# A change to a kernel

A Trainium2 kernel in raw Bass. Each change is traced through the code before it is run; then its result is given, and at the end why.

## The inputs

From the reference program:

~~~python
D_MODEL = 1024
BATCH = 1
SEQ = 256
DEPTH = 1
N_MEM = 256
EPS = 1e-6
GLA_HEADS = 4
GLA_DK = D_MODEL // 16
GLA_DV = D_MODEL // 8
GLA_RANK = 16
GLA_GATE_NORMALIZER = 16.0
GLA_CHUNK = 64
MOBA_HEADS = 4
MOBA_DH = D_MODEL // 16
MOBA_BLOCK = 256
MOBA_TOPK = 3
MOBA_QBLOCK = 128
MEM_HEADS = 4
MEM_DH = D_MODEL // 16
GLA_QK_W = GLA_HEADS * GLA_DK
GLA_V_W = GLA_HEADS * GLA_DV
MOBA_W = MOBA_HEADS * MOBA_DH
MEM_W = MEM_HEADS * MEM_DH
D_MIX = GLA_V_W + MOBA_W + MEM_W
IN_SPLITS = (GLA_QK_W, GLA_QK_W, GLA_V_W, GLA_V_W, GLA_RANK, MOBA_W, MOBA_W, MOBA_W, MEM_W)
D_IN = sum(IN_SPLITS)
N_GROUPS = 4
EXPERTS_PER_GROUP = 8
N_EXPERTS = N_GROUPS * EXPERTS_PER_GROUP
MOE_TOPK = 2
MOE_FF = D_MODEL // 2
MOE_BLOCK = 128
DEPTH_2 = 2
N_MIXERS = 2
N_ATTN_LAYERS = (DEPTH_2 + 1) // 2
N_SSM_LAYERS = DEPTH_2 // 2
HEAD_DIM = 64
N_HEADS = D_MODEL // (2 * HEAD_DIM)
Q_BLOCK = 128
REL_BUCKETS = 32
REL_MAX_DIST = 128
GROUP_CH = 16
GROUPS = D_MODEL // GROUP_CH
SSM_STATE = 64
def setup_inputs(seed=0):
    out = dict(first_inputs(seed))
    for name, value in second_inputs(seed + 1).items():
        if name != "x":
            out[name + "_2"] = value
    return out
def setup_inputs(seed=0):
    import zlib
    import numpy as np
    out = dict(_drawn_inputs(seed))
    spreads = {}
    factors = {'mem_norm_g': 8.0,
     'gla_out_norm_g': 22.44,
     'moba_q_norm_g': 31.181,
     'moba_k_norm_g': 27.407,
     'mem_q_norm_g': 8.0,
     'mem_k_norm_g': 8.0,
     'b_router_group': 51.615,
     'b_router_expert': 24.718,
     'ssm_lam_re_2': 200.0,
     'ssm_c_re_2': 123.528,
     'ssm_c_im_2': 124.536,
     'ssm_b_glu_2': 64.0,
     'b_gla_gk': 3.259,
     'ffn_norm_g': 7.601,
     'attn_subln_g_2': 43.768,
     'ssm_lam_im_2': 33.328,
     'ssm_log_dt_2': 37.248,
     'ssm_b_re_2': 45.736,
     'ssm_b_im_2': 45.584,
     'norm_g_2': 8.0,
     'attn_lam_2': 8.0,
     'rel_bias_2': 5.897,
     'ple_w_gate_2': 3.753}
    for name, (base, spread) in spreads.items():
        noise = np.random.default_rng([zlib.crc32(name.encode()), seed]).standard_normal(out[name].shape)
        drawn = base * np.exp(spread * noise) if base else spread * noise
        out[name] = jnp.asarray(drawn.astype(out[name].dtype))
    for name, factor in factors.items():
        out[name] = (out[name] * factor).astype(out[name].dtype)
    return out
~~~

## The kernel

This version passes the check below. Parts that the changes do not touch are left out, as marked.

~~~python
from contextlib import ExitStack
import math
import numpy as np
import concourse.bass as bass
from concourse import mybir
F32 = mybir.dt.float32
U32 = mybir.dt.uint32
I32 = mybir.dt.int32
F32R = mybir.dt.float32r
ALU = mybir.AluOpType
ACT = mybir.ActivationFunctionType
AX = mybir.AxisListType
T = 256
D = 1024
NSLOT = 7
SCR = 20500
UNIT = 3072
NEXP = 32
CAP = 64
FF_TILES = 22
NEG = -1e30
MAGIC = 12582912.0
TWO_PI = 2.0 * math.pi
SMALL = [
    ("attn_g", 8), ("mem_g", 8), ("ffn_g", 8), ("b_gk", 2), ("gla_g", 1), ("mbq_g", 1), ("mbk_g", 1),
    ("mq_g", 1), ("mk_g", 1), ("norm_g", 128), ("subln_g", 1), ("lam_re", 32), ("lam_im", 32),
    ("log_dt", 32), ("ssm_d", 8), ("b_glu", 16), ("lamv", 256), ("rbias", 36), ("w_r", 288),
    ("w_gk", 256), ("relb", 16),
]
CONST = [
    ("ident", 128), ("anti", 128), ("onesD", 128), ("onesB", 128), ("ones128", 128), ("mask", 128), ("tiew", 8),
    ("eps", 1), ("zero", 1), ("halfpi", 1), ("scanm", 256), ("tvec", 256), ("bucket", 512), ("cut", 512),
    ("before", 128), ("ones", 128),
]
def columns(table):
    at, out = 0, {}
    for name, n in table:
        out[name] = (at, at + n)
        at += n
    return out, at
SCOL, NSC = columns(SMALL)
CCOL, NCC = columns(CONST)
class Eng:
    def __init__(self, name, sem):
        self.name, self.sem, self.n, self.q, self.seen = name, sem, 0, [], {}
    def wait(self, *toks):
        for t in toks:
            if t is None:
                continue
            sem, v = t
            if self.seen.get(id(sem), 0) >= v:
                continue
            self.seen[id(sem)] = v
            self.q.append(lambda e, sem=sem, v=v: e.wait_ge(sem, v))
    def do(self, fn, *toks, inc=True):
        self.wait(*toks)
        if inc:
            self.n += 1
            self.q.append(lambda e: fn(e).then_inc(self.sem, 1))
            return (self.sem, self.n)
        self.q.append(fn)
        return None
    def enter(self, sem):
        self.saved = (self.sem, self.n, self.q, self.seen)
        self.sem, self.n, self.q, self.seen = sem, 0, [], {}
    def leave(self, flag):
        part = self.q
        self.sem, self.n, self.q, self.seen = self.saved
        def body(e):
            v = e.value_load(flag)
            with e.If(v != 0):
                for f in part:
                    f(e)
        self.q.append(body)
    @property
    def last(self):
        return (self.sem, self.n) if self.n else None
def program(nc, A, out, stage):
    with ExitStack() as ctx, ExitStack() as ctx_areas:
        def sb(name, shape, dt=F32):
            return ctx.enter_context(nc.sbuf_tensor(name, shape, dt))
        def sem(name):
            return ctx.enter_context(nc.semaphore(name))
        pe, act, dve, pool = (Eng(n, sem("s_" + n)) for n in ("pe", "act", "dve", "pool"))
        ring = sb("ring", [128, NSLOT, UNIT])
        s_ring = [sem(f"s_ring{i}") for i in range(NSLOT)]
        xT = sb("xT", [128, 8, T])
        hT = sb("hT", [128, 8, T])
        sq = sb("sq", [128, 8, T])
        small = sb("small", [128, NSC])
        cst = sb("cst", [128, NCC])
        rstd = sb("rstd", [128, 2, 2 * T])
        flag = sb("flag", [1, 1], I32)
        area = {"n": 0}
        def part(kind):
            if "ctx" in area:
                area["ctx"].close()
            c = area["ctx"] = ctx_areas.enter_context(ExitStack())
            area["n"] += 1
            n = area["n"]
            get = lambda name, shape, dt: c.enter_context(nc.sbuf_tensor(f"{name}{n}", shape, dt))
            if kind == "scr":
                area["scr"] = get("scr", [128, SCR], F32)
            else:
                for name, shape in (("gu", [128, 2, 2, 2048]), ("dn", [128, 3, 2, 1024]), ("hx", [128, 2, 8, T]),
                                    ("hh", [128, 2, 2, T])):
                    area[name] = get(name, shape, F32R)
        acc = ctx.enter_context(nc.psum_tensor("acc", [128, 4, 512], F32))
        wkt = [ctx.enter_context(nc.psum_tensor(f"wk{i}", [128, 512], F32)) for i in range(4)]
        def sm(name, a=0, b=None):
            s, e = SCOL[name]
            return small[:, s + a:(e if b is None else s + b)]
        def cs(name, a=0, b=None):
            s, e = CCOL[name]
            return cst[:, s + a:(e if b is None else s + b)]
        units = []
        released = {}
        branch = {}
        s_ringb = [sem(f"s_ringb{i}") for i in range(NSLOT)]
        def unit(src, ncols):
            n = len(units)
            units.append((src, ncols))
            if branch.get("on"):
                s = (n + branch["at"]) % NSLOT
                return n, ring[:, s, 0:ncols], (s_ringb[s], 16 * (n // NSLOT + 1))
            s = n % NSLOT
            return n, ring[:, s, 0:ncols], (s_ring[s], 16 * (n // NSLOT + 1))
        def release(n, tok):
            released[n] = tok
        def chunk(src):
            n, w, t = unit(src, 2048)
            return n, w.rearrange("p (k n) -> p k n", k=8), t
        loads = []
        def load(dst, src, *toks):
            s = sem(f"s_ld{len(loads)}")
            loads.append(s)
            act.wait(*toks)
            act.q.append(lambda e: e.dma_start(dst, src).then_inc(s, 16))
            return (s, 16)
        wk_free = [None] * 4
        wk_at = [0]
        wk_n = [4]
        def bank():
            i = wk_at[0] % wk_n[0]
            wk_at[0] += 1
            free = wk_free[i]
            assert free != "busy"
            wk_free[i] = "busy"
            return i, wkt[i], free
        acc_free = [None]
        def mm(out_, lhsT, rhs, start, stop, *toks, inc=False, skip=False):
            return pe.do(lambda e: e.matmul(out_, lhsT, rhs, start=start, stop=stop, skip_group_check=skip),
                         *toks, inc=inc)
        def tr(out_, in_, *toks, inc=False):
            return pe.do(lambda e: e.transpose(out_, in_, cs("ident")), *toks, inc=inc)
        def A_(out_, in_, func, *toks, **kw):
            return act.do(lambda e: e.activation(out_, in_, func, **kw), *toks, act.last)
        def tt(out_, a, b, op, *toks, eng=None):
            g = eng or dve
            return g.do(lambda e: e.tensor_tensor(out_, a, b, op), *toks, g.last)
        def ts(out_, a, s1, s2, op0, op1, *toks, eng=None):
            g = eng or dve
            if s2 is None:
                return g.do(lambda e: e.tensor_scalar(out_, a, s1, None, op0), *toks, g.last)
            return g.do(lambda e: e.tensor_scalar(out_, a, s1, s2, op0, op1), *toks, g.last)
        def stt(out_, a, s, b, op0, op1, *toks):
            return dve.do(lambda e: e.scalar_tensor_tensor(out=out_, in0=a, scalar=s, in1=b, op0=op0, op1=op1),
                          *toks, dve.last)
        def cp(out_, a, *toks):
            return dve.do(lambda e: e.tensor_copy(out_, a), *toks, dve.last)
        def memset(out_, v, *toks, eng=None):
            g = eng or dve
            return g.do(lambda e: e.memset(out_, v), *toks, g.last)
        def recip(out_, a, *toks):
            return dve.do(lambda e: e.reciprocal(out_, a), *toks, dve.last)
        def red(out_, a, op, *toks, negate=False, axis=AX.X):
            return dve.do(lambda e: e.tensor_reduce(out_, a, axis, op, negate=negate), *toks, dve.last)
        def fence(kind=None):
            if kind:
                part(kind)
            last = [g.last for g in (pe, act, dve, pool)]
            for g in (pe, act, dve, pool):
                g.wait(*last)
        MUL, ADD, SUB, MAX, MIN = ALU.mult, ALU.add, ALU.subtract, ALU.max, ALU.min
        t_x = load(xT[:, :, :], A["xT"].rearrange("(k p) t -> p k t", p=128))
        t_cst = load(cst[:, :], A["cst"])
        t_sm = load(small[:, :], A["small"])
        for g in (pe, act, dve, pool):
            g.wait(t_cst, t_sm)
        dve.wait(t_x)
        def bc(ap, n):
            return ap.rearrange("p (o t) -> p o t", o=1).broadcast_to([128, n, ap.shape[-1]])
        rs_free = [None, None]
        rs_at = [0]
        def stat(src, ones, ntile, groups, *toks):
            r = rs_at[0] % 2
            rs_at[0] += 1
            t = A_(sq[:, 0:ntile, :], src, ACT.Square, *toks, pe.last)
            i, b, free = bank()
            n = len(groups)
            for gi, grp in enumerate(groups):
                for k in grp:
                    tok = mm(b[:, gi * T:(gi + 1) * T], ones, sq[:, k, :], k == grp[0], k == grp[-1],
                             t, free, inc=True if k == grp[-1] else False)
            t = A_(rstd[:, r, 0:n * T], b[:, 0:n * T], ACT.Sqrt, tok, rs_free[r], bias=cs("eps"))
            wk_free[i] = t
            t = recip(rstd[:, r, 0:n * T], rstd[:, r, 0:n * T], t)
            return [rstd[:, r, g * T:(g + 1) * T] for g in range(n)], t, r
        def norm_in(dst, src, g, *toks):
            rs, t, r = stat(src[:, :, :], cs("onesD"), 8, [list(range(8))], dve.last, *toks)
            for k in range(8):
                t2 = stt(dst[:, k, :], src[:, k, :], g[:, k:k + 1], rs[0], MUL, MUL, t, pe.last)
            rs_free[r] = t2
            return t2
        def norm_add(src, g, *toks, half=False):
            i, b, free = bank()
            if half:
                ts(g, g, 0.5, None, MUL, None)
            for k in range(8):
                t = A_(sq[:, k, :], src[:, k, :], ACT.Square, *toks, pe.last)
                tok = mm(b[:, 0:T], cs("onesD"), sq[:, k, :], k == 0, k == 7, t, free, inc=(k == 7))
            r = rs_at[0] % 2
            rs_at[0] += 1
            t = A_(rstd[:, r, 0:T], b[:, 0:T], ACT.Sqrt, tok, rs_free[r], bias=cs("eps"))
            wk_free[i] = t
            t = recip(rstd[:, r, 0:T], rstd[:, r, 0:T], t)
            out_ = []
            for k in range(8):
                stt(sq[:, k, :], src[:, k, :], g[:, k:k + 1], rstd[:, r, 0:T], MUL, MUL, tok)
                out_.append(tt(xT[:, k, :], xT[:, k, :], sq[:, k, :], ADD))
            acc_free[0] = dve.last
            rs_free[r] = dve.last
            return out_
        def acc_tile(k):
            return acc[:, k // 2, (k % 2) * T:(k % 2 + 1) * T]
        acc3 = acc[:, :, :].rearrange("p b (h t) -> p (b h) t", t=T)
        def lin_fm(lhs, nk, rhs, ntiles, evac, *toks):
            for i0 in range(0, ntiles, 2):
                n = min(2, ntiles - i0)
                i, b, free = bank()
                for j in range(n):
                    for k in range(nk):
                        tok = mm(b[:, j * T:(j + 1) * T], lhs(k, i0 + j), rhs(k), k == 0, k == nk - 1,
                                 *toks, free, inc=(k == nk - 1 and j == n - 1))
                wk_free[i] = evac(i0, n, b, tok)
        def lin_acc(nk, lhs, rhs, *toks, k0=True, k1=True, tiles=range(8)):
            for k in range(nk):
                for d in tiles:
                    tok = mm(acc_tile(d), lhs(k, d), rhs(k), k0 and k == 0 and d % 2 == 0,
                             k1 and k == nk - 1, *toks, acc_free[0], inc=(k == nk - 1 and d == tiles[-1]), skip=True)
            return tok
        gb_free = {"s": [None] * 3, "h": [None] * 3}
        def glu(src, nunits, rhs, gsil, ghid, scale=None, *toks):
            pend = []
            state = {"last": None}
            def down(f, h, th, un, w, last):
                for d in range(8):
                    off = 2048 + d * 128
                    tok = mm(acc_tile(d), w[:, off:off + 128], h, f == 0 and d % 2 == 0, last,
                             th, acc_free[0], inc=(d == 7), skip=True)
                gb_free["h"][f % 3] = tok
                release(un, tok)
                state["last"] = tok
            for f in range(nunits):
# ... lines 265 to 276 left out
                if scale is not None:
                    row, tr_ = scale(f)
                    t2 = tt(h, h, row, MUL, tr_)
                pend.append((f, h, t2, un, w, f == nunits - 1))
                if len(pend) > 1:
                    down(*pend.pop(0))
            down(*pend.pop(0))
            return state["last"]
        def project(src, x, *toks):
            for c in range(4):
                un, wo, tw = chunk(src[c])
                tok = lin_acc(8, lambda k, d: wo[:, k, (d % 2) * 128:(d % 2 + 1) * 128], lambda k: x[:, k, :],
                              tw, *toks, tiles=range(2 * c, 2 * c + 2))
                release(un, tok)
            return tok
        class Scr:
            def __init__(self):
                self.at = 0
            def get(self, *shape):
                n = int(np.prod(shape))
                ap = area["scr"][:, self.at:self.at + n]
                self.at += n
                assert self.at <= SCR, self.at
                if len(shape) == 2:
                    ap = ap.rearrange("p (a b) -> p a b", a=shape[0])
                elif len(shape) == 3:
                    ap = ap.rearrange("p (a b c) -> p a b c", a=shape[0], b=shape[1])
                return ap
        def softmax_rows(S, st, *toks, src=None):
            src = S if src is None else src
            t = red(st[:, 0, :], src, MAX, *toks, negate=True)
            for q in range(2):
                t = A_(S[:, q, :], src[:, q, :], ACT.Exp, t, bias=st[:, 0, q:q + 1], accum_out=st[:, 1, q:q + 1])
            return recip(st[:, 2, :], st[:, 1, :], t)
        def transpose_p(P, pT, *toks, free_pT=None):
            i, b, free = bank()
            for kt in range(2):
                for q in range(2):
                    t = tr(b[:, kt * T + q * 128:kt * T + (q + 1) * 128], P[:, q, kt * 128:(kt + 1) * 128],
                           *toks, free, inc=(kt == 1 and q == 1))
            t2 = A_(pT, b[:, :].rearrange("p (a b) -> p a b", a=2), ACT.Copy, t, free_pT)
            wk_free[i] = t2
            return t, t2
# ... lines 320 to 381 left out
        def q_evac(i0, n, b, tok):
            for j in range(2):
                for o in range(2):
                    p = slice(64 * o, 64 * o + 64)
                    t = stt(qz[p, 2 * j + o, :], b[p, j * T:(j + 1) * T], 0.125, expP[p, j, :], MUL, MUL, tok, t_n, z0)
            return t
        def k_evac(i0, n, b, tok):
            b3 = b[:, :].rearrange("p (a t) -> p a t", a=2)
            tt(kinv, b3, expN, MUL, tok, t_n)
            return tt(kendT, b3, expE, MUL, t_e)
# ... lines 392 to 452 left out
            def r_evac(i0, n, b, tok):
                return A_(rsil[:, 2 * c:2 * c + 2, :], b[:, :].rearrange("p (a t) -> p a t", a=2), ACT.Silu, tok)
# ... lines 455 to 473 left out
            def ev(i0, n, b, tok):
                b3 = b[:, :].rearrange("p (a t) -> p a t", a=2)
                rs, t, r = stat(b3, cs("onesB"), 2, [[0], [1]], tok)
                for j in range(2):
                    if dst_f is not None:
                        t2 = stt(dst_f[:, j, :], b3[:, j, :], sm(gname), rs[j], MUL, MUL, t)
                    else:
                        for o in range(2):
                            p = slice(64 * o, 64 * o + 64)
                            t2 = stt(dst_z[p, 2 * j + o, :], b3[p, j, :], sm(gname)[p, :], rs[j][p, :], MUL, MUL, t, z)
                rs_free[r] = t2
                return t2
# ... lines 486 to 538 left out
        def finish(src=xT):
            s = sem("s_fin")
            act.wait(dve.last, act.last)
            act.q.append(lambda e: e.dma_start(out.rearrange("(k p) t -> p k t", p=128), src[:, :, :]).then_inc(s, 16))
            act.q.append(lambda e: e.wait_ge(s, 16))
        def emit():
            block = ctx.enter_context(nc.Block())
# ... lines 546 to 564 left out
            def play(g):
                def body(e):
                    for f in g.q:
                        f(e)
                return body
# ... lines 570 to 583 left out
        L = S2.get(2, 36)
        R = S2.get(2, 96)
# ... lines 586 to 599 left out
        def onehot(dst, src, mx, n):
            tt(dst, src, mx.broadcast_to([128, 2, n]), ALU.is_ge)
            tw_ = cs("tiew").rearrange("p (o t) -> p o t", o=1)[:, :, 0:n].broadcast_to([128, 2, n])
            tt(dst, dst, tw_, MUL)
            m = R[:, :, 95:96]
            red(m, dst, MAX)
            return tt(dst, dst, m.broadcast_to([128, 2, n]), ALU.is_equal)
# ... lines 607 to 642 left out
        M = S2.get(2, 32)
# ... lines 644 to 647 left out
        SG = [S2.get(2, 128) for _ in range(2)]
        G = [S2.get(T) for _ in range(2)]
# ... lines 650 to 663 left out
        rank = b[:, 0:64].rearrange("p (a n) -> p a n", a=2)
        ts(late, rank, float(CAP), None, ALU.is_ge, None, tok)
        tt(late, late, comb, MUL)
        red(mx[:, 0:1], b[:, 64:96], MAX)
        t_fl = ts(flag[:, :], mx[0:1, 0:1], float(CAP), None, ALU.is_gt, None)
        ts(posm, rank, 1.0, None, ADD, None)
        wk_free[i] = dve.last
# ... lines 671 to 682 left out
        NP = NEXP // 2
        it64 = cs("tvec", 0, 64).rearrange("p (a b t) -> p a b t", a=1, b=1).broadcast_to([128, 2, 2, 64])
        t_sg, t_G, t_X, t_Yp, t_ysm, f_X, f_Y, f_ysm, f_sg, f_G = {}, {}, {}, {}, {}, {}, {}, {}, {}, {}
        def choose(p):
            x = p % 2
            v = posm[:, :, 2 * p:2 * p + 2].rearrange("p a (b o) -> p a b o", o=1).broadcast_to([128, 2, 2, 64])
            c = comb[:, :, 2 * p:2 * p + 2].rearrange("p a (b o) -> p a b o", o=1).broadcast_to([128, 2, 2, 64])
            tt(Sel[x], v, it64, ALU.is_equal, f_sg.get(p - 2), t_pos)
            if CAP < 64:
                tt(Sel[x][:, :, :, CAP:], Sel[x][:, :, :, CAP:], Sel[x][:, :, :, CAP:], SUB)
            t_sg[p] = tt(SG[x].rearrange("p a (b t) -> p a b t", b=2), Sel[x], c, MUL)
        def gather(p):
# ... lines 695 to 712 left out
        def turn(p):
            x = p % 2
            for hf in range(2):
                i, b, free = bank()
                for k in range(4):
                    tok = tr(b[:, k * 128:(k + 1) * 128], Yp[x][:, 4 * hf + k, :], t_Yp[p], free, inc=(k == 3))
                t = A_(ysm[x][:, hf * 512:(hf + 1) * 512], b[:, :], ACT.Copy, tok, f_ysm.get(p - 2))
                wk_free[i] = t
            t_ysm[p] = t
            f_Y[p] = tok
        def combine(p):
            x = p % 2
            for d in range(8):
                tok = mm(acc_tile(d), ysm[x][:, d * 128:(d + 1) * 128], G[x], p == 0 and d % 2 == 0, p == NP - 1,
                         t_ysm[p], t_G[p], acc_free[0], inc=(d == 7), skip=True)
            f_ysm[p] = f_G[p] = tok
            return tok
# ... lines 730 to 747 left out
        for f in range(4 * NEXP):
# ... lines 749 to 761 left out
            wk_free[i] = s_free[f % 3] = t2
            pend.append((f, un, w, t2))
            if len(pend) > 1:
                moe_down(*pend.pop(0))
# ... lines 766 to 784 left out
        before = [g.last for g in engines]
        for g in engines:
            g.wait(t_fl)
        for g in engines:
            g.enter(sem("s_b" + g.name))
            g.wait(*before)
        wk_free[:] = [None] * 4
# ... lines 792 to 801 left out
        def expert_row(f):
            e_ = f // 4
            if e_ not in row:
                i, b, free = bank()
                tok = mm(b[:, 0:T], sel[0:32, e_, :], combT[0:32, :], True, True, t_cT, free, inc=True)
                t = A_(cb[:, e_ % 2, :], b[:, 0:T], ACT.Copy, tok, cb_free[e_ % 2])
                wk_free[i] = t
                row[e_] = t
            if f % 4 == 3:
                cb_free[e_ % 2] = (dve.sem, dve.n + 1)
            return cb[:, e_ % 2, :], row[e_]
        main_units, main_released = list(units), dict(released)
# ... lines 814 to 832 left out
        def ffn(i, j, xtok):
            fence("ffn")
            GU, DN, HX, HH = (area[n] for n in ("gu", "dn", "hx", "hh"))
            a = (i * 8 + 4 * j) * 8
            g = sm("norm_g", a, a + 8)
            NF = FF_TILES
# ... lines 839 to 842 left out
            def split_gu(f):
                wt[f] = un, w, tw = unit(A["u_ffn"][(2 * i + j) * FF_TILES + f], UNIT)
                hi, lo = GU[:, f % 2, 0, :], GU[:, f % 2, 1, :]
                t = A_(hi, w[:, 0:2048], ACT.Copy, tw, f_gu.get(f - 2))
                t_gu[f] = tt(lo, w[:, 0:2048], hi.bitcast(F32), SUB, t)
            def split_dn(f):
                un, w, tw = wt[f]
                hi, lo = DN[:, f % 3, 0, :], DN[:, f % 3, 1, :]
                t = A_(hi, w[:, 2048:3072], ACT.Copy, tw, f_dn.get(f - 3))
                t_dn[f] = tt(lo, w[:, 2048:3072], hi.bitcast(F32), SUB, t)
                release(un, t_dn[f])
            split_gu(0)
            split_dn(0)
            for k in range(8):
                t = A_(HX[:, 0, k, :], xT[:, k, :], ACT.Copy, xtok[k], scale=g[:, k:k + 1])
                t_hx.append(stt(HX[:, 1, k, :], xT[:, k, :], g[:, k:k + 1], HX[:, 0, k, :].bitcast(F32), MUL, SUB, t))
                t_sq.append(A_(sq[:, k, :], xT[:, k, :], ACT.Square))
            isq, bsq, freesq = bank()
            r = rs_at[0] % 2
            rs_at[0] += 1
            row = rstd[:, r, 0:T]
            THREE = ((0, 0), (0, 1), (1, 0))
            hid_free = [None, None]
            t_hid = {}
            def down(f, last):
                h, hs = HH[:, f % 2], DN[:, f % 3]
                for d in range(8):
                    for n, (x, y) in enumerate(THREE):
                        tok = mm(acc_tile(d), hs[:, x, d * 128:(d + 1) * 128], h[:, y, :],
                                 f == 0 and d % 2 == 0 and n == 0, last and n == 2,
                                 t_hid[f], t_dn[f], acc_free[0], inc=(d == 7 and n == 2), skip=True)
                hid_free[f % 2] = f_dn[f] = tok
                return tok
# ... lines 876 to 908 left out
        def ng(i, g):
            return sm("norm_g", (i * 8 + g) * 8, (i * 8 + g + 1) * 8)
        def ple(i):
            fence("scr")
            S = Scr()
# ... lines 914 to 922 left out
                def ev(i0, n, b, tok):
                    return A_(sg[:, 2 * c4:2 * c4 + 2, :], b[:, :].rearrange("p (a t) -> p a t", a=2), ACT.Sigmoid, tok)
# ... lines 925 to 942 left out
        V = S3.get(2, 1024)
# ... lines 944 to 956 left out
        wk_free[i] = t
        s_rv = sem("s_rv")
        act.wait(t)
        rdram = A["rscratch"]
        act.q.append(lambda e: e.dma_start(rdram, rvec[0:16, :]).then_inc(s_rv, 16))
        lv = sm("lamv").rearrange("p (a b n) -> p a b n", a=2, b=2)
        tt(lamt, lv[:, :, 0, :], lv[:, :, 1, :], MUL)
# ... lines 964 to 972 left out
            def ev(i0, n, b, tok):
                c = base + i0
                b3 = b[:, :].rearrange("p (a t) -> p a t", a=2)
                if c >= 8:
                    return A_(kf[:, c - 8:c - 6, :], b3, ACT.Copy, tok)
                q4 = qz2[:, 2 * c:2 * c + 4, :].rearrange("p (a m) t -> p a m t", m=2)
                A_(q4[0:64, :, 0, :], b3[0:64, :, :], ACT.Copy, tok, z, scale=0.125)
                return A_(q4[64:128, :, 1, :], b3[64:128, :, :], ACT.Copy, tok, scale=0.125)
# ... lines 981 to 993 left out
        for h in range(8):
# ... lines 995 to 997 left out
            for m in range(2):
                src = bass.AP(tensor=rdram.tensor, offset=rdram.offset + (2 * h + m) * 512,
                              ap=[[1, 128], [1, 384]])
                sbt.append(load(bh[:, m, :], src))
            Ss = []
            for m in range(2):
# ... lines 1004 to 1013 left out
                wk_free[i] = act.last
                Ss.append((S, s_))
            (P0, r0), (P1, r1) = Ss
            lmh = lm[h % 2]
# ... lines 1018 to 1070 left out
        def frac(dst, src, tmp):
            ts(tmp, src, MAGIC, None, ADD, None)
            ts(tmp, tmp, MAGIC, None, SUB, None)
            return tt(dst, src, tmp, SUB)
        def sincos(s_out, c_out, f, tmp, *toks):
            A_(s_out, f, ACT.Sin, *toks, scale=TWO_PI * (1 - 1e-7))
            A_(tmp, f, ACT.Abs)
            return A_(c_out, tmp, ACT.Sin, scale=-TWO_PI, bias=cs("halfpi"))
# ... lines 1079 to 1113 left out
        for s in range(32):
# ... lines 1115 to 1127 left out
            P, Q = pr[x2], ww[x2]
# ... lines 1129 to 1138 left out
            M = md[x2]
# ... lines 1140 to 1162 left out
            def ev_gate(i0, n, b, tok):
                for j in range(2):
                    c = 2 * u + j
                    t = A_(zs[:, j, :], b[:, j * T:(j + 1) * T], ACT.Sigmoid, tok, dve.last, bias=sm("b_glu", 8 + c, 9 + c))
                return t
            def ev_val(i0, n, b, tok):
                for j in range(2):
                    c = 2 * u + j
                    t = stt(zz[:, c, :], b[:, j * T:(j + 1) * T], sm("b_glu", c, c + 1), zs[:, j, :], ADD, MUL, tok, act.last)
                return t
# ... lines 1173 to 1190 left out
def _ktile(w, cols=None):
    K, N = w.shape
    return np.ascontiguousarray(w.reshape(K // 128, 128, N).transpose(1, 0, 2).reshape(128, -1))
def _glu_units(wg, wu, wd):
    n, _, F = wg.shape
    f = F // 128
    out = np.empty((n, f, 128, UNIT), wg.dtype)
    for a, w in enumerate((wg, wu)):
        out[..., a * 1024:(a + 1) * 1024] = w.reshape(n, 8, 128, f, 128).transpose(0, 3, 2, 1, 4).reshape(n, f, 128, 1024)
    out[..., 2048:] = wd.reshape(n, f, 128, 1024)
    return out.reshape(n * f, 128, UNIT)
def _chunks(w):
    return np.stack([_ktile(w[:, c:c + 256]) for c in range(0, w.shape[1], 256)])
def _feat(v):
    return v.reshape(-1, 8, 128).transpose(2, 0, 1).reshape(128, -1)
def _constants():
    c = np.zeros((128, NCC), np.float32)
    def put(name, v):
        a, b = CCOL[name]
        c[:, a:b] = v
# ... lines 1211 to 1262 left out
    def put(name, v):
        x, y = SCOL[name]
        s[0:v.shape[0], x:y] = v
# ... lines 1266 to 1274 left out
    def states(v):
        return v.reshape(32, 128).T
# ... lines 1277 to 1302 left out
STAGE = 9
def kernel(**inputs):
# ... lines 1305 to 1311 left out
    for name, a in lay.items():
        arrays[f"in_{name}"] = a
        A[name] = nc.dram_tensor(f"in_{name}", a.shape, _mybir.dt.from_np(a.dtype), kind="ExternalInput").ap()
# ... lines 1315 to 1319 left out
    A["rscratch"] = nc.dram_tensor("rscratch", (16, 512), F32, kind="Internal").ap()
    out = nc.dram_tensor("out_0", (D, T), F32, kind="ExternalOutput").ap()
# ... lines 1322 to 1326 left out
~~~

## The check

Each version is built for the chip and then run in the instruction-level simulator with its race detector on. The run must end, and the outputs must be finite and agree with the reference within bounds. A version can fail by a data race, a semaphore race, a deadlock, NaN or inf, wrong values, a read of memory that it has not written, or a refusal by the build. The simulator fills memory that was never written with NaN and refuses most reads of bytes that still belong to an earlier tile.

## Change 1, to the kernel above

~~~diff
--- before.py
+++ after.py
@@ -16,7 +16,7 @@
 SCR = 20500
 UNIT = 3072
 NEXP = 32
-CAP = 64
+CAP = 12
 FF_TILES = 22
 NEG = -1e30
 MAGIC = 12582912.0
~~~

### Trace

1. The diff has one hunk: `CAP = 64` becomes `CAP = 12`. Among printed lines it reaches the operand of `late`, the threshold of `flag`, and the guard plus slice in `choose`. No shape, bank, tag or semaphore is sized by it in those lines; `it64`, `Sel` and `SG` keep their literal 64 or 128, and `G` its `T`.

2. Does slot selection still agree with `late`? `ts(late, rank, float(CAP), None, ALU.is_ge, None, tok)` marks ranks 12 and up, and `tt(late, late, comb, MUL)` leaves their weights. `choose` compares `posm`, built from `rank + 1`, with 64 consecutive values of `tvec`. The adjustment of `posm` and the first value of `tvec` are left out. With 64, indices 0 to 63 had to match exactly the ranks not marked late, so index s stands for rank s. Clearing indices 12 to 63 leaves ranks 0 to 11. Rank 11 is selected and not late; rank 12 is late and not selected. The two sets partition the tokens with no gap or double count.

3. Is the newly emitted instruction legal? `if CAP < 64:` was false and is now true, so each pair gains `tt(Sel[x][:, :, :, CAP:], ..., SUB)`. Its shape is [128, 2, 2, 52], starting at element 12 with innermost step 1 and three free dimensions. The neighbouring `is_equal` already carries three free dimensions, one of them a zero-step broadcast that cannot merge. Both inputs start on the same partition, so the Trainium skill's hang condition for two SBUF inputs in different quadrants does not arise. Output equals input exactly, element for element, with no shifted overlap.

4. Could the clear read unwritten or in-flight bytes? For p = 0, x = 0, the `is_equal` writes all 2*2*64 elements first. `tt` passes `g.last`, so the SUB waits for that write's semaphore, and the multiply into `SG[0]` waits for the SUB. The values are 0 or 1, so the difference is 0 and never NaN. For p = 1 the other buffer is used; for p = 8, `f_sg.get(6)` guards buffer 0 before the first write; p = 15 does the same with `f_sg.get(13)` on buffer 1. The SUB adds one to `dve.n`, and later tokens are computed from that count. `t_sg[p]` is returned after the SUB, so a reader holding it sees the cleared buffer. `gather` is partly left out.

5. What do empty slots yield? A zero column of `Sel` gives a zero gathered column and a zero weight in `SG`. The expert then adds nothing at slots 12 to 63, which is what happened for short experts with 64. No division by a slot count is printed.

6. Is the overflow part taken? `t_fl = ts(flag[:, :], mx[0:1, 0:1], float(CAP), None, ALU.is_gt, None)`. Two experts per token over 256 tokens give 512 assignments, and 512 / 32 = 16, so some expert has at least 16. 16 > 12, so `flag` is 1 on any input, whereas with 64 it depended on routing. The branch must be correct in itself.

7. Are flag reads and branch counts ordered? Each engine runs `g.wait(t_fl)` before `leave` appends `e.value_load(flag)`. `enter` gives a fresh semaphore with count 0 and empty `seen`; `g.wait(*before)` then orders the branch behind every engine's earlier work, PSUM evacuation included, so `wk_free[:] = [None] * 4` loses no dependency.

8. Do ring counts in the branch hold? It uses `s_ringb`, with value `16 * (n // NSLOT + 1)`. If n restarts at 0, as the saved `main_units` suggests, n = 0 to 6 wait for 16, n = 7 waits for 32 on the same slot, and n = 127 waits for 16 * 19 = 304. `branch["at"]` only rotates the slot. Loads issued in `emit` and the tail of the branch are left out.

9. Does `expert_row` reuse `cb` safely? Experts 0 and 2 share `cb[:, 0, :]`. At f = 3, `cb_free[0] = (dve.sem, dve.n + 1)` names the next DVE instruction, and `glu` next emits `tt(h, h, row, MUL, tr_)` on DVE, the last reader. Expert 2's copy waits for it on the branch semaphore. This closes.

10. Forecast: the split at rank 12 is exact, the new SUB is legal and ordered, and the branch certainly runs. The riskiest new access is the branch's own traffic in ring and PSUM: `g.wait(*before)` closes the PSUM part in print, and the separate `s_ringb` counts the ring arrivals; its unprinted loads and end keep some doubt. No printed line shows a fault, so a pass is expected.

Verdict before the run: it passes the check (chance of passing: 70 in 100).

### Result

The version deadlocked.

~~~text
DeadlockException: Deadlock detected!
simulate(): machine quiescent with 42 timeline(s) still parked — deadlock:
  core 0 I-17603: parked on SemWait { wait: SyncWait { sync_type: semaphore, id: 123, ant_name: Some("s_bpe"), wait_mode: sem_ge_imm, wait_value: Some(1), wait_reg: None }, receive_overhead_ns: 7 }
  core 0 I-22642: parked on SemWait { wait: SyncWait { sync_type: semaphore, id: 123, ant_name: Some("s_bpe"), wait_mode: sem_ge_imm, wait_value: Some(2), wait_reg: None }, receive_overhead_ns: 8 }
  core 0 I-25196: parked on SemWait { wait: SyncWait { sync_type: semaphore, id: 100, ant_name: Some("s_pe"), wait_mode: sem_ge_imm, wait_value: Some(475), wait_reg: None }, receive_overhead_ns: 8 }
  core 0 I-353: parked on SemWait { wait: SyncWait { sync_type: semaphore, id: 123, ant_name: Some("s_bpe"), wait_mode: sem_ge_imm, wait_value: Some(5), wait_reg: None }, receive_overhead_ns: 0 }
  core 0 I-5351: parked on SemWait { wait: SyncWait { sync_type: semaphore, id: 125, ant_name: Some("s_bdve"), wait_mode: sem_ge_imm, wait_value: Some(1), wait_reg: None }, receive_overhead_ns: 29 }
[cut]
~~~

## Trying a fix

The printed waits want `s_bpe` at 1, 2 and 5 and `s_bdve` at 1, beside one on `s_pe` at 475; the message is cut. No printed wait on a branch semaphore is above 5, so the branch counts never started. In `do`, `lambda e: fn(e).then_inc(self.sem, 1)` reads `self.sem` when `play` replays the queue, after `leave` has restored the main semaphore. Branch instructions therefore increment `s_pe` or `s_dve`, while their returned tokens name `s_bpe` or `s_bdve`. `CAP = 12` makes an expert exceed it (512 / 32 = 16), setting `flag` and running this code. The semaphore must be bound when the instruction is queued. Doing that in `do` covers all engines. `wait` already binds `sem=sem`, and `load` and `finish` use a local.

~~~diff
--- before.py
+++ after.py
@@ -57,5 +57,5 @@
         if inc:
             self.n += 1
-            self.q.append(lambda e: fn(e).then_inc(self.sem, 1))
+            self.q.append(lambda e, sem=self.sem: fn(e).then_inc(sem, 1))
             return (self.sem, self.n)
         self.q.append(fn)
~~~

Each queued instruction now increments the semaphore that its token names, so `s_bpe` and `s_bdve` rise and the main counts are no longer advanced by the branch. Main code keeps its semaphores, and no instruction, buffer or space total is added. The remaining risk is that the branch now runs to its end for the first time: its left-out loads, accumulation and final tokens could hide a race or a wrong sum. That leaves moderate doubt. Chance of passing: 80 in 100.

The patched version passed the check.

The run confirms the cause: with the semaphore bound at queueing, the branch runs to its end. The calls of `leave` for this branch are in left-out lines; that they come before `play` is inferred, and the parked waits and the passing run agree with it. The patched version was not run on a chip. The patch cures the fault and gives up neither an overlap nor any part of `CAP = 12`. In the cause, "is above 5, so the branch counts never started" does not follow; the waits for 1 show that `s_bpe` and `s_bdve` were still 0. No other printed place needs mending.

## Why change 1 failed

The semaphore that an instruction increments has to be the one its token names. Where `self.sem` changes between queueing and replay, as here, the queued closure must keep the value it had at queueing. The rule comes from the code (Python closure binding). A chip would be harmed too: by the code it would wait on the same never-raised semaphores and hang (not run). The kernel with `CAP = 64` keeps the same line; its passing run was likely protected by a zero `flag` that skipped the body.

The trace in hindsight. Step 7 went wrong, and step 9 repeated it. Step 7 said `enter` "gives a fresh semaphore with count 0" and checked only the wait side, assuming that instructions queued after `enter` raise that semaphore. Asking which object `self.sem` names at play time would have settled it: the lambda in `wait` has default arguments, and the one in `do` has none.

Step 9's "This closes" is false, because the token on `s_bdve` is never met. Step 10's claim that no printed line shows a fault falls with it; its separate `s_ringb` was not the matter, since the patch left the ring semaphores as they were and the run passed.

Step 6 was right and decisive: the branch must run, so it "must be correct in itself".

To carry over. When a changed constant makes a previously skipped branch run, check for each queued closure there whether the semaphore it increments is bound at tracing or at play, and match it to the one its waits name.
